# A change to a kernel

A Trainium2 kernel in raw Bass. Each change is traced through the code before it is run; then its result is given, and at the end why.

## The inputs

From the reference program:

~~~python
D_MODEL = 1024
BATCH = 1
SEQ = 1024
DEPTH = 1
CHUNK = 64
Q_BLOCK = 128
D_PLE = 256
D_MIX = D_MODEL
RET_WIDTH = D_MIX // 2
RET_HEADS = 4
RET_HEAD_DIM = RET_WIDTH // RET_HEADS
MLA_HEADS = 4
MLA_NOPE_DIM = 128
MLA_ROPE_DIM = 64
MLA_V_DIM = (D_MIX - RET_WIDTH) // MLA_HEADS
MLA_QK_DIM = MLA_NOPE_DIM + MLA_ROPE_DIM
Q_LORA = 256
KV_LORA = 128
D_FF = -(-8 * D_MODEL // (3 * 256)) * 256
ROPE_BASE = 10000.0
RMS_EPS = 1e-6
GN_EPS = 1e-5
IN_SIZES = (RET_WIDTH, RET_WIDTH, RET_WIDTH, RET_WIDTH, Q_LORA, KV_LORA, MLA_ROPE_DIM)
IN_COLS = sum(IN_SIZES)
IN_SPLITS = tuple(int(v) for v in np.cumsum(IN_SIZES)[:-1])
kernel_name = "hybrid_retention_mla_block"
_drawn_inputs = setup_inputs
def setup_inputs(seed: int = 0) -> dict:
    key = jax.random.key(seed)
    ks = jax.random.split(key, 20)
    f32 = jnp.float32
    def w(k, shape, fan_in):
        return jax.random.normal(k, shape, f32) * (fan_in ** -0.5)
    def gain(k, shape):
        return 1.0 + 0.02 * jax.random.normal(k, shape, f32)
    start = jax.random.randint(ks[2], (BATCH, 1), 0, 4096, dtype=jnp.int32)
    positions = (start + jnp.arange(SEQ, dtype=jnp.int32)[None, :]).astype(jnp.int32)
    return {
        "x": jax.random.normal(ks[0], (BATCH, SEQ, D_MODEL), f32),
        "p": jax.random.normal(ks[1], (DEPTH, BATCH, SEQ, D_PLE), f32),
        "positions": positions,
        "mix_norm_g": gain(ks[3], (DEPTH, D_MODEL)),
        "w_in": w(ks[4], (DEPTH, D_MODEL, IN_COLS), D_MODEL),
        "q_norm_g": gain(ks[5], (DEPTH, Q_LORA)),
        "w_uq": w(ks[6], (DEPTH, Q_LORA, MLA_HEADS * MLA_QK_DIM), Q_LORA),
        "kv_norm_g": gain(ks[7], (DEPTH, KV_LORA)),
        "w_ukv": w(ks[8], (DEPTH, KV_LORA, MLA_HEADS * (MLA_NOPE_DIM + MLA_V_DIM)), KV_LORA),
        "w_o": w(ks[9], (DEPTH, D_MIX, D_MODEL), D_MIX),
        "ffn_norm_g": gain(ks[10], (DEPTH, D_MODEL)),
        "w_ffn_gate": w(ks[11], (DEPTH, D_MODEL, D_FF), D_MODEL),
        "w_ffn_up": w(ks[12], (DEPTH, D_MODEL, D_FF), D_MODEL),
        "w_ffn_down": w(ks[13], (DEPTH, D_FF, D_MODEL), D_FF),
        "ple_norm_g": gain(ks[14], (DEPTH, D_MODEL)),
        "w_ple_gate": w(ks[15], (DEPTH, D_MODEL, D_MODEL), D_MODEL),
        "w_ple_proj": w(ks[16], (DEPTH, D_PLE, D_MODEL), D_PLE),
        "final_norm_g": gain(ks[17], (D_MODEL,)),
    }
def setup_inputs(seed=0):
    import zlib
    import numpy as np
    out = dict(_drawn_inputs(seed))
    spreads = {}
    factors = {'mix_norm_g': 3.549,
     'q_norm_g': 8.0,
     'kv_norm_g': 8.0,
     'ffn_norm_g': 4.538,
     'ple_norm_g': 8.0,
     'final_norm_g': 2.872}
    for name, (base, spread) in spreads.items():
        noise = np.random.default_rng([zlib.crc32(name.encode()), seed]).standard_normal(out[name].shape)
        drawn = base * np.exp(spread * noise) if base else spread * noise
        out[name] = __import__('jax').numpy.asarray(drawn.astype(out[name].dtype))
    for name, factor in factors.items():
        out[name] = (out[name] * factor).astype(out[name].dtype)
    return out
~~~

## The kernel

This version passes the check below. Parts that the changes do not touch are left out, as marked.

~~~python
from contextlib import ExitStack
import numpy as np
import concourse.bass as bass
from concourse import mybir
F32 = mybir.dt.float32
F32R = mybir.dt.float32r
I32 = mybir.dt.int32
ALU = mybir.AluOpType
ACT = mybir.ActivationFunctionType
AXX = mybir.AxisListType.X
P = 128
S = 1024
D = 1024
T = S // P
K = D // P
CHUNK = 64
HEADS = 4
HD = 128
ROPE = 64
QL, KVL = 256, 128
MLA_IN = QL + KVL + ROPE
QK = HD + ROPE
FF = 2816
GROUP = 2
NG = FF // P // GROUP
PLE = 256
HALF = 512
EPS, GN_EPS = 1e-6, 1e-5
SCALE = float(QK) ** -0.5
# ... lines 30 to 35 left out
C_IDENT, C_INV, C_DEC = 0, P, P + 64
# ... lines 37 to 42 left out
    half = HD // 2
# ... lines 44 to 56 left out
def build(nc, t_in, out):
    ctx = ExitStack()
    with ctx:
        def sb(name, shape, dt=F32):
            return ctx.enter_context(nc.sbuf_tensor(name, shape, dt))
        def sem(name):
            return ctx.enter_context(nc.semaphore(name))
        X = sb("X", [P, T * D])
        HTH = sb("HTH", [P, K, S], F32R)
        HTL = sb("HTL", [P, K, S], F32R)
        WF = sb("WF", [P, 20480], F32R)
        RAW = sb("RAW", [P, 4096])
# ... lines 69 to 71 left out
        GB = sb("GB", [P, D])
        GC = sb("GC", [P, QL + KVL])
        POS = sb("POS", [P, T], I32)
        POSF = sb("POSF", [P, T])
        NEGH = sb("NEGH", [P, 16])
# ... lines 77 to 82 stand in the diff
        COS, SIN = TAB[:, 0], TAB[:, 1]
        JUNK = TAB[:, :, :, :].rearrange("p a t n -> p (a t n)")
        RET = X[:, 0:T * HALF].rearrange("p (t n) -> p t n", t=T)
        CKV = X[:, T * HALF:2 * T * HALF].rearrange("p (t n) -> p t n", t=T)
        VALL = CKV
        QDEC = GB[:, HALF:2 * HALF]
        def tmp(a, n):
            return TMP[:, a:a + n]
# ... lines 91 to 111 stand in the diff
        w_hi, w_lo = sem("w_hi"), sem("w_lo")
        s_setup, s_tab, s_sin = sem("s_setup"), sem("s_tab"), sem("s_sin")
        lat_done, ckv_out = sem("lat_done"), sem("ckv_out")
# ... lines 115 to 118 left out
        def raw(m):
            return RAW[:, (m % 4) * 1024:(m % 4) * 1024 + 1024]
        M_LAT, M_RET, M_WO0, M_WO1, M_FFN = 0, 4, 20, 24, 28
        M_PLE = M_FFN + NG * 6
        def arrived(eng, m, more=0):
            eng.wait_ge(s_raw[m % 4], 16 * (m // 4 + 1) + more)
        def split_hi(e, m, dst, src, more=0):
            arrived(e, m, more * 4)
            nc.scalar.copy(dst, src).then_inc(w_hi, 1)
# ... lines 128 to 148 stand in the diff
                if before:
# ... lines 150 to 155 left out
        def norm_squares(e, s, t, col, src, junk):
            nc.scalar.activation(junk, src, ACT.Square, accum_out=ST[:, col + t:col + t + 1]).then_inc(s.squares, 1)
        def norm_rstd(e, s, t, col):
            e.wait_ge(s.squares, t + 1)
            c = ST[:, col + t:col + t + 1]
            r = ST[:, col + 8 + t:col + 9 + t]
            nc.gpsimd.tensor_scalar(c, c, 1.0 / D, EPS, ALU.mult, ALU.add).then_inc(s.mean, 1)
            e.wait_ge(s.mean, t + 1)
            nc.gpsimd.tensor_tensor(r, c, NEGH[:, 0:1], ALU.pow).then_inc(s.rstd, 1)
        def norm_rows(e, s, t, col, src, dst):
# ... lines 166 to 180 stand in the diff
                src = bank(2 * (t % 2) + j).rearrange("p (k n) -> p k n", k=4)
                nc.scalar.copy(HTH[:, 4 * j:4 * j + 4, t * P:t * P + P], src).then_inc(s.hi, 1)
        def turned_lo(e, s, t):
            for j in range(2):
                e.wait_ge(s.hi, 2 * t + j + 1)
                src = bank(2 * (t % 2) + j).rearrange("p (k n) -> p k n", k=4)
                d = slice(t * P, t * P + P)
                nc.vector.tensor_tensor(HTL[:, 4 * j:4 * j + 4, d], src,
                                        HTH[:, 4 * j:4 * j + 4, d].bitcast(F32), ALU.subtract).then_inc(s.lo, 1)
# ... lines 190 to 196 stand in the diff
                            w[:, 2 * m:2 * m + 2, 4 * HALF:4 * HALF + MLA_IN]).then_inc(s_raw[m % 4], 16)
            for t in range(1, 4):
                e.dma_start(X3[:, t, :], t_in["x"][t * P:(t + 1) * P, :]).then_inc(s_x[t], 16)
            e.dma_start(CST[:, C_INV:C_END], t_in["table"][:, C_INV:C_END]).then_inc(s_const, 16)
            e.dma_start(POS[:, :], t_in["positions"]).then_inc(s_const, 16)
# ... lines 202 to 214 stand in the diff
                e.wait_ge(ckv_out, 3 * t + 2)
                q, kv = ST[:, 16 + 2 * t:17 + 2 * t], ST[:, 17 + 2 * t:18 + 2 * t]
                nc.gpsimd.tensor_scalar(q, q, 1.0 / QL, EPS, ALU.mult, ALU.add).then_inc(lat_mean, 1)
                nc.gpsimd.tensor_scalar(kv, kv, 1.0 / KVL, EPS, ALU.mult, ALU.add).then_inc(lat_mean, 1)
                e.wait_ge(lat_mean, 2 * t + 2)
# ... lines 220 to 229 stand in the diff
        def act_1(e):
            def squares(t):
                e.wait_ge(s_x[t % 4], 16 * (t // 4 + 1))
# ... lines 233 to 254 stand in the diff
            e.wait_ge(lat_done, t + 1)
# ... lines 256 to 264 stand in the diff
            ang = COS
            turns = tmp(1536, 512).rearrange("p (t n) -> p t n", t=T)
            def link(i):
                n[0] += 1
# ... lines 269 to 275 stand in the diff
            link(nc.vector.tensor_scalar(turns, ang, 1.0 / TWO_PI, ROUND, ALU.mult, ALU.add))
            link(nc.vector.tensor_scalar(turns, turns, ROUND, None, ALU.subtract))
# ... lines 278 to 282 left out
        def tables_act(e):
            e.wait_ge(s_tab, N_TAB)
            turns = tmp(1536, 512).rearrange("p (t n) -> p t n", t=T)
            nc.scalar.activation(SIN, COS, ACT.Sin).then_inc(s_sin, 1)
# ... lines 287 to 308 stand in the diff
                    latent_rows(e, t - 3)
# ... lines 310 to 316 stand in the diff
                w = table[:, :, 0:64:2].unsqueeze(2).to_broadcast([P, T, 2, 32])
                nc.vector.tensor_tensor(x, z, w, ALU.mult).then_inc(lat_rope, 1)
# ... lines 319 to 323 left out
        def latent_rows(e, t):
            e.wait_ge(lat_rstd, t + 1)
            e.wait_ge(ckv_out, 3 * t + 3)
            for n, (a, b) in enumerate(((0, QL), (QL, QL + KVL))):
                c = CKV[:, t, a:b]
                nc.vector.scalar_tensor_tensor(c, c, ST[:, 32 + 2 * t + n:33 + 2 * t + n], GC[:, a:b],
# ... lines 330 to 344 stand in the diff
        r_scores, r_probs, r_okv = sem("r_scores"), sem("r_probs"), sem("r_okv")
# ... lines 346 to 349 left out
        def Z(u):
            return tmp((u % 4) * 512, 512)
# ... lines 352 to 409 left out
        def act_2(e):
            with e.Fori(0, HEADS * T // UNITS) as i:
                B = i * UNITS
                for s in range(UNITS + 3):
                    if s < UNITS:
                        e.wait_ge(z_proj, B + s + 1)
# ... lines 416 to 423 stand in the diff
                        e.wait_ge(r_scores, B + max(0, u - 1))
                        e.wait_ge(qd_out, B + max(0, u - 1))
                        nc.scalar.copy(QKT[u % 2], bank(B_T, 2 * P)).then_inc(qk_out, 1)
                    if s < UNITS and s % 2 == 0:
                        hh, c = s // T, s % T // 2
                        e.wait_ge(z_proj, B + hh * T)
# ... lines 430 to 437 stand in the diff
                B = i * UNITS
                for s in range(UNITS + 3):
# ... lines 440 to 451 left out
                    if 0 <= u < UNITS:
# ... lines 453 to 457 left out
                        e.wait_ge(gn_rows, B + u + 1)
# ... lines 459 to 468 stand in the diff
                e.wait_ge(rot, B * 3)
# ... lines 470 to 476 stand in the diff
                        ab = AB.rearrange("p (x g n) -> p x g n", x=2, g=4)
# ... lines 478 to 500 left out
                    if 0 <= u < UNITS:
# ... lines 502 to 513 left out
                        nc.vector.tensor_scalar(ON[u % 2], bank(B_O[u % 2], P), ST[:, 64:65], ST[:, 66:67],
                                                ALU.subtract, ALU.mult).then_inc(gn_rows, 1)
                    if s < UNITS and s % 2 == 0:
# ... lines 517 to 525 stand in the diff
# ... lines 526 to 544 left out
        QA, QB, QRF = ([tmp(a, 256), tmp(a + 256, 256)] for a in (0, 512, 1024))
        QS = [tmp(2048, 512), tmp(2560, 512)]
        PT = [tmp(2048, 1024), tmp(3072, 1024)]
        VH = GB[:, :].rearrange("p (t n) -> p t n", t=T)
# ... lines 549 to 653 left out
            def turn(t):
                e.wait_ge(b_qs, 2 * t + 2)
                if t < 4:
                    e.wait_ge(lat_lo, T)
                else:
                    e.wait_ge(b_qr, t - 3)
                for h in range(HEADS):
                    last = nc.tensor.transpose(PS[:, t % 4, h * P:h * P + P], QS[t % 2][:, h * P:h * P + P], ident)
                last.then_inc(b_turn, 1)
# ... lines 663 to 733 left out
            def turn(t):
                e.wait_ge(a_prob, h * T + t + 1)
                e.wait_ge(a_pt, h * T + t)
                for j in range(t + 1):
                    last = nc.tensor.transpose(PS[:, 4 + j // 4, (j % 4) * P:(j % 4) * P + P],
                                               tmp((t % 2) * 1024 + j * P, P), ident)
                last.then_inc(a_turn, 1)
# ... lines 741 to 887 left out
        f_s, f_w_hi, f_w_lo, f_prod = sem("f_s"), sem("f_w_hi"), sem("f_w_lo"), sem("f_prod")
        f_dup, f_p5, f_u4, f_c22 = sem("f_dup"), sem("f_p5"), sem("f_u4"), sem("f_c22")
        f_silu0, f_silu1, f_h0, f_h1 = sem("f_silu0"), sem("f_silu1"), sem("f_h0"), sem("f_h1")
# ... lines 891 to 893 left out
        d_hi, d_lo, f_down, f_added = sem("d_hi"), sem("d_lo"), sem("f_down"), sem("f_added")
        NB = FF // P
        HID = nc.dram_tensor("hid", (FF, S), F32, kind="Internal").ap()
# ... lines 897 to 1014 left out
        def turn_rows(s, i):
            b = 2 * (i % 2)
            for k in range(K):
                last = nc.tensor.transpose(PS[:, b + k // 4, (k % 4) * P:(k % 4) * P + P],
                                           tmp(2048 + (i % 2) * 1024 + k * P, P), ident)
            last.then_inc(s.turned, 1)
        def ffn_squares(e, i):
            t = ORD[i]
            e.wait_ge(o_added, T + i + 1)
            if i:
# ... lines 1025 to 1038 stand in the diff
            x = X3[:, t, lo:lo + n]
            nc.vector.tensor_tensor(x, x, src, ALU.add).then_inc(done, 1)
# ... lines 1041 to 1105 left out
        def dve_4(e):
# ... lines 1107 to 1139 left out
            for half in range(2):
                for i in range(T):
# ... lines 1142 to 1147 left out
                    if half == 0 and i in (3, 5):
                        which = (i - 3) // 2
                        e.wait_ge(f_w_hi, 7 if which else 3)
                        nc.vector.tensor_tensor(z_part(which, 1, 0, 1024), raw_gu(0, 1024 * which, 1024),
                                                z_part(which, 0, 0, 1024).bitcast(F32),
                                                ALU.subtract).then_inc(f_w_lo, 3 + which)
                    if half == 1:
                        if i >= 1:
                            if i == 1:
                                e.wait_ge(s_gain, 32)
                            rows_x(e, n_ffn, i - 1, ORD[i - 1], 48)
                        if i >= 2:
                            if i % 2:
# ... lines 1161 to 1233 left out
        def sp_5(e):
# ... lines 1235 to 1250 left out
            for g in range(1, NG):
# ... lines 1252 to 1257 stand in the diff
                if n < 2:
                    e.wait_ge(s_h0, 16 * (r + 1))
                    e.wait_ge(s_h1, 16 * (r + 1))
                src = HID if n < 2 else t_in["w_ffn_down"]
# ... lines 1262 to 1316 left out
        def act_block(e, j):
# ... lines 1318 to 1337 left out
            e.wait_ge(f_h0, j)
            nc.scalar.activation(SILU0, a, ACT.Silu).then_inc(f_silu0, 1)
# ... lines 1340 to 1345 stand in the diff
            if more:
                weight_hi(e, j + 1, "S4")
                weight_hi(e, j + 1, "A22")
        def dve_block(e, j):
# ... lines 1350 to 1377 left out
            e.wait_ge(s_h1, 16 * j)
# ... lines 1379 to 1384 stand in the diff
        def pool_5(e):
            for j in range(2, NB):
# ... lines 1387 to 1395 left out
        def down_hi(e, g, n):
            e.wait_ge(s_d[n], 16 * (g + 1))
            if g == 0:
                e.wait_ge(f_prod, upto(NB - 1, "S2" if n < 2 else "S3"))
            elif g < 3:
                e.wait_ge(f_prod, 7 * NB)
            else:
                e.wait_ge(f_down, 16 * (g - 1))
            nc.scalar.copy(down_part(g, n, 0), raw(n)).then_inc(d_hi, 1)
        def down_lo(e, g, n):
            e.wait_ge(d_hi, 4 * g + n + 1)
            nc.vector.tensor_tensor(down_part(g, n, 1), raw(n), down_part(g, n, 0).bitcast(F32),
                                    ALU.subtract).then_inc(d_lo, 1)
        def pe_down(e, g, more=None):
            e.wait_ge(d_lo, 4 * g + 4)
            for t in range(T):
                for half in range(2):
# ... lines 1413 to 1416 left out
                    for jj in range(GROUP):
# ... lines 1418 to 1421 left out
                        last = nc.tensor.matmul(dst, h_l, w_h, start=False, stop=(jj == GROUP - 1))
                    last.then_inc(f_down, 1)
                if more:
                    more(t)
# ... lines 1426 to 1445 stand in the diff
                e.wait_ge(f_added, 16 * (g - 1) + n + 1)
            add_x(e, bank(4 + (16 * g + n) % 4), n // 2, (n % 2) * HALF, HALF, f_added)
# ... lines 1448 to 1455 stand in the diff
                for n in range(16):
# ... lines 1457 to 1466 stand in the diff
        PTP = [WF[:, c:c + 2048].rearrange("p (k n) -> p k n", k=2) for c in (8192, 10240)]
        GATE_AT = ((0, 4096), (12288, 0))
        SIG = [JUNK[:, 0:HALF], JUNK[:, HALF:2 * HALF]]
        def piece_at(z):
            if z < 2:
# ... lines 1472 to 1516 stand in the diff
            return PS[:, 5 + 2 * (t % 2), 0:2 * P].rearrange("p (k n) -> p k n", k=2)
        def act_6(e):
            def p_high(t):
                e.wait_ge(p_turned, t + 1)
                if t == 0:
# ... lines 1522 to 1546 stand in the diff
            piece_hi(e, 8)
            piece_hi(e, 9)
# ... lines 1549 to 1562 left out
        def dve_6(e):
            def p_low(t):
                e.wait_ge(p_hi, t + 1)
                nc.vector.tensor_tensor(p_part(t, 1), p_bank(t), p_part(t, 0).bitcast(F32),
# ... lines 1567 to 1594 stand in the diff
# ... lines 1595 to 1597 left out
            out_rows(e, T - 1)
        def out_rows(e, t):
            if t == 0:
                e.wait_ge(s_gain, 64)
                e.wait_ge(e_lo, 10)
            if t >= 4:
# ... lines 1604 to 1628 stand in the diff
                    for k in range(2):
                        last = nc.tensor.transpose(PS[:, 5 + 2 * (u % 2), k * P:k * P + P], PIN[:, t, k * P:k * P + P], ident)
                    last.then_inc(p_turned, 1)
                    e.wait_ge(n_ple.lo, 2 * t + 2)
                for kh in range(2):
                    e.wait_ge(e_lo, 2 + 4 * half + 2 * kh + 2)
                    for k in range(4):
# ... lines 1636 to 1639 left out
# ... lines 1640 to 1645 stand in the diff
                    for n, (x, y) in enumerate(((0, 0), (0, 1), (1, 0))):
                        a = PW + 2048 * k + 1024 * y + HALF * half
# ... lines 1648 to 1655 stand in the diff
# ... lines 1656 to 1698 left out
def kernel(x, p, positions, mix_norm_g, w_in, q_norm_g, w_uq, kv_norm_g, w_ukv, w_o,
# ... lines 1700 to 1704 left out
    arrays = {
        "x": np.asarray(x)[0],
        "p": np.asarray(p)[0, 0],
        "positions": np.asarray(positions).reshape(T, P).T,
        "w_in": np.asarray(w_in)[0], "w_uq": np.asarray(w_uq)[0], "w_ukv": np.asarray(w_ukv)[0],
# ... lines 1710 to 1718 stand in the diff
    maps, t_in = {}, {}
# ... lines 1720 to 1722 left out
        t_in[name] = nc.dram_tensor("in_" + name, a.shape, mybir.dt.from_np(a.dtype), kind="ExternalInput").ap()
# ... lines 1724 to 1727 left out
~~~

## The check

Each version is built for the chip and then run in the instruction-level simulator with its race detector on. The run must end, and the outputs must be finite and agree with the reference within bounds. A version can fail by a data race, a semaphore race, a deadlock, NaN or inf, wrong values, a read of memory that it has not written, or a refusal by the build. The simulator fills memory that was never written with NaN and refuses most reads of bytes that still belong to an earlier tile.

## Change 1, to the kernel above

~~~diff
--- before.py
+++ after.py
@@ -77,6 +77,7 @@
         PIH = sb("PIH", [P, 1])
         GNE = sb("GNE", [P, 1])
         ST = sb("ST", [P, 128])
+        GK = sb("GK", [P, 3 * K])
         PS = ctx.enter_context(nc.psum_tensor("PS", [P, 8, HALF], F32))
         ident = CST[:, C_IDENT:C_IDENT + P]
         X3 = X[:, :].rearrange("p (t n) -> p t n", t=T)
@@ -91,21 +92,22 @@
         def bank(b, n=HALF):
             return PS[:, b, 0:n]
         class Norm:
-            def __init__(self, name, turned=True, split=True):
+            def __init__(self, name, rows=True, turned=True, split=True):
                 self.squares = sem(name + "_squares")
                 self.mean = sem(name + "_mean")
                 self.rstd = sem(name + "_rstd")
-                self.normed = sem(name + "_normed")
+                if rows:
+                    self.normed = sem(name + "_normed")
                 if turned:
                     self.turned = sem(name + "_turned")
                 if split:
                     self.hi = sem(name + "_hi")
                     self.lo = sem(name + "_lo")
-        n_mix, n_ple = Norm("mix"), Norm("ple")
+        n_mix, n_ple = Norm("mix", rows=False), Norm("ple", rows=False)
         n_ffn, n_out = Norm("ffn", split=False), Norm("final", turned=False, split=False)
         s_decay = sem("s_decay")
         s_att = sem("s_att")
-        s_ident, s_const, s_gain = sem("s_ident"), sem("s_const"), sem("s_gain")
+        s_ident, s_const, s_gain, s_gk = sem("s_ident"), sem("s_const"), sem("s_gain"), sem("s_gk")
         s_x = [sem(f"s_x{i}") for i in range(4)]
         s_raw = [sem(f"s_raw{i}") for i in range(4)]
         s_rawb = [sem(f"s_rawb{i}") for i in range(4)]
@@ -128,21 +130,27 @@
         def split_lo(e, m, dst, hi, src, more=0):
             e.wait_ge(w_hi, m + 1 + more)
             nc.vector.tensor_tensor(dst, src, hi.bitcast(F32), ALU.subtract).then_inc(w_lo, 1)
-        def granule_hi(e, g, c, m, n=HALF, more=0):
+        def granule_hi(e, g, c, m):
             a = g * 8192 + c * 1024
-            src, dst = raw(m), WF[:, a:a + 1024]
-            if n < HALF:
-                src = src[:, 0:2 * n].rearrange("p (k n) -> p k n", k=2)
-                dst = dst.rearrange("p (k n) -> p k n", k=2)[:, :, 0:n]
-            split_hi(e, m, dst, src, more)
-        def granule_lo(e, g, c, m, n=HALF, more=0):
+            split_hi(e, m, WF[:, a:a + 1024], raw(m))
+        def granule_lo(e, g, c, m):
             a = g * 8192 + c * 1024
-            src, hi, dst = raw(m), WF[:, a:a + 1024], WF[:, a + 4096:a + 5120]
-            if n < HALF:
-                src = src[:, 0:2 * n].rearrange("p (k n) -> p k n", k=2)
-                hi = hi.rearrange("p (k n) -> p k n", k=2)[:, :, 0:n]
-                dst = dst.rearrange("p (k n) -> p k n", k=2)[:, :, 0:n]
-            split_lo(e, m, dst, hi, src, more)
+            split_lo(e, m, WF[:, a + 4096:a + 5120], WF[:, a:a + 1024], raw(m))
+        def gained_hi(dst, src, gain):
+            return nc.scalar.activation(dst, src, ACT.Copy, scale=gain)
+        def gained_lo(dst, src, hi, gain):
+            return nc.vector.scalar_tensor_tensor(dst, src, gain, hi.bitcast(F32), ALU.mult, ALU.subtract)
+        def mixed_hi(gains, g, c, src, n=HALF):
+            for i in range(2):
+                a = g * 8192 + c * 1024 + i * HALF
+                last = gained_hi(WF[:, a:a + n], src[:, i * n:i * n + n], gains[:, 2 * c + i:2 * c + i + 1])
+            last.then_inc(w_hi, 1)
+        def mixed_lo(gains, g, c, src, n=HALF):
+            for i in range(2):
+                a = g * 8192 + c * 1024 + i * HALF
+                last = gained_lo(WF[:, a + 4096:a + 4096 + n], src[:, i * n:i * n + n], WF[:, a:a + n],
+                                 gains[:, 2 * c + i:2 * c + i + 1])
+            last.then_inc(w_lo, 1)
         def product(dst, tile, slot, n=HALF, before=None):
             tok = slice(tile * P, tile * P + P)
             for k in range(K):
@@ -166,15 +174,15 @@
             e.wait_ge(s.rstd, t + 1)
             r = ST[:, col + 8 + t:col + 9 + t]
             nc.vector.scalar_tensor_tensor(dst, src, r, GB[:, :], ALU.mult, ALU.mult).then_inc(s.normed, 1)
-        def norm_turn(e, s, t):
-            e.wait_ge(s.normed, t + 1)
+        def norm_turn(e, s, t, src):
             if t >= 2:
                 e.wait_ge(s.lo, 2 * t - 2)
             b = 2 * (t % 2)
             for k in range(K):
-                last = nc.tensor.transpose(PS[:, b + k // 4, (k % 4) * P:(k % 4) * P + P],
-                                           tmp(2048 + (t % 2) * 1024 + k * P, P), ident)
+                last = nc.tensor.transpose(PS[:, b + k // 4, (k % 4) * P:(k % 4) * P + P], src[:, k * P:k * P + P], ident)
             last.then_inc(s.turned, 1)
+        def rstd_of(col, t):
+            return ST[:, col + 8 + t:col + 9 + t]
         def turned_hi(e, s, t):
             e.wait_ge(s.turned, t + 1)
             for j in range(2):
@@ -190,7 +198,8 @@
         def sp_1(e):
             e.dma_start(X3[:, 0, :], t_in["x"][0:P, :]).then_inc(s_x[0], 16)
             e.dma_start(ident, t_in["table"][:, C_IDENT:C_IDENT + P]).then_inc(s_ident, 16)
-            e.dma_start(GB[:, :], t_in["mix_norm_g"].partition_broadcast(P)).then_inc(s_gain, 16)
+            e.dma_start(GK[:, 0:K], t_in["mix_gain"]).then_inc(s_gk, 16)
+            e.dma_start(GK[:, 2 * K:3 * K], t_in["ple_gain"]).then_inc(s_gk, 16)
             w = t_in["w_in"].rearrange("(k p) n -> p k n", p=P)
             for m in range(4):
                 e.dma_start(raw(m)[:, 0:2 * MLA_IN].rearrange("p (k n) -> p k n", k=2),
@@ -202,13 +211,15 @@
             e.dma_start(GC[:, 0:QL], t_in["q_norm_g"].partition_broadcast(P)).then_inc(s_const, 16)
             e.dma_start(GC[:, QL:QL + KVL], t_in["kv_norm_g"].partition_broadcast(P)).then_inc(s_const, 16)
             for t in range(4, T):
-                e.wait_ge(n_mix.normed, t - 3)
+                e.wait_ge(n_mix.turned, t - 3)
+                e.wait_ge(n_mix.squares, t - 3)
                 e.dma_start(X3[:, t % 4, :], t_in["x"][t * P:(t + 1) * P, :]).then_inc(s_x[t % 4], 16)
         def pool_setup(e):
             nc.gpsimd.memset(NEGH[:, :], -0.5).then_inc(s_setup, 1)
             nc.gpsimd.memset(PIH[:, :], float(np.pi / 2)).then_inc(s_setup, 1)
             nc.gpsimd.memset(GNE[:, :], GN_EPS).then_inc(s_setup, 1)
-            e.wait_ge(s_setup, 3)
+            nc.gpsimd.memset(GK[:, K:2 * K], 1.0).then_inc(s_setup, 1)
+            e.wait_ge(s_setup, 4)
         def pool_1(e):
             pool_setup(e)
             def latent_rstd(t):
@@ -220,10 +231,9 @@
                 nc.gpsimd.tensor_tensor(ST[:, 32 + 2 * t:34 + 2 * t], ST[:, 16 + 2 * t:18 + 2 * t], NEGH[:, 0:2],
                                         ALU.pow).then_inc(lat_rstd, 1)
             norm_rstd(e, n_mix, 0, 0)
-            norm_rstd(e, n_mix, 1, 0)
-            for t in range(T):
-                if t + 2 < T:
-                    norm_rstd(e, n_mix, t + 2, 0)
+            for t in range(T):
+                if t + 1 < T:
+                    norm_rstd(e, n_mix, t + 1, 0)
                 if t >= 1:
                     latent_rstd(t - 1)
             latent_rstd(T - 1)
@@ -233,22 +243,25 @@
                 if t:
                     e.wait_ge(n_mix.squares, t)
                 norm_squares(e, n_mix, t, 0, X3[:, t % 4, :], tmp(0, 1024))
+            e.wait_ge(s_gk, 32)
+            for c in range(4):
+                arrived(e, c)
+                mixed_hi(GK, 0, c, raw(c), MLA_IN)
+                if c == 0:
+                    turned_hi(e, n_mix, 0)
             squares(0)
-            for c in range(4):
-                granule_hi(e, 0, c, c, MLA_IN)
-            squares(1)
-            for t in range(T):
-                turned_hi(e, n_mix, t)
-                if t + 2 < T:
-                    squares(t + 2)
+            for t in range(T):
+                if t + 1 < T:
+                    turned_hi(e, n_mix, t + 1)
+                    squares(t + 1)
                 if t >= 1:
                     latent_out(e, t - 1)
                 if t >= 4:
+                    arrived(e, M_RET + t - 4)
                     e.wait_ge(s_rawb[t - 4], 16)
-                    granule_hi(e, 1, t - 4, M_RET + t - 4)
+                    mixed_hi(GK, 1, t - 4, raw(t))
                 if t == 3:
                     tables_act(e)
-            e.wait_ge(n_mix.normed, T)
             e.dma_start(QDEC, t_in["query_decay"]).then_inc(s_decay, 16)
             latent_out(e, T - 1)
         def latent_out(e, t):
@@ -256,9 +269,12 @@
             b = PS[:, 4 + t % 2]
             if t:
                 e.wait_ge(ckv_out, 3 * t)
-            nc.scalar.activation(SINK_Q, b[:, 0:QL], ACT.Square, accum_out=ST[:, 16 + 2 * t:17 + 2 * t]).then_inc(ckv_out, 1)
-            nc.scalar.activation(SINK_KV, b[:, QL:QL + KVL], ACT.Square, accum_out=ST[:, 17 + 2 * t:18 + 2 * t]).then_inc(ckv_out, 1)
-            nc.scalar.copy(CKV[:, t, 0:MLA_IN], b[:, 0:MLA_IN]).then_inc(ckv_out, 1)
+            e.wait_ge(n_mix.rstd, t + 1)
+            r = rstd_of(0, t)
+            nc.scalar.activation(SINK_Q, b[:, 0:QL], ACT.Square, scale=r, accum_out=ST[:, 16 + 2 * t:17 + 2 * t]).then_inc(ckv_out, 1)
+            nc.scalar.activation(SINK_KV, b[:, QL:QL + KVL], ACT.Square, scale=r,
+                                 accum_out=ST[:, 17 + 2 * t:18 + 2 * t]).then_inc(ckv_out, 1)
+            nc.scalar.activation(CKV[:, t, 0:MLA_IN], b[:, 0:MLA_IN], ACT.Copy, scale=r).then_inc(ckv_out, 1)
         SINK_Q, SINK_KV = tmp(1024, QL), tmp(1280, KVL)
         def tables_dve(e):
             n = [0]
@@ -269,7 +285,7 @@
                 i.then_inc(s_tab, 1)
                 e.wait_ge(s_tab, n[0])
             e.wait_ge(s_const, 16 * 4)
-            e.wait_ge(s_setup, 2)
+            e.wait_ge(s_setup, 4)
             link(nc.vector.tensor_copy(POSF[:, :], POS[:, :]))
             link(nc.vector.tensor_tensor(ang, POSF[:, :].unsqueeze(2).to_broadcast([P, T, 64]),
                                          CST[:, C_INV:C_INV + 64].unsqueeze(1).to_broadcast([P, T, 64]), ALU.mult))
@@ -287,22 +303,19 @@
             e.wait_ge(s_sin, 1)
             nc.scalar.activation(COS, turns, ACT.Sin, bias=PIH[:, 0:1], scale=-1.0).then_inc(s_sin, 1)
         def dve_1(e):
-            def rows(t):
-                if t == 0:
-                    e.wait_ge(s_gain, 16)
-                if t >= 2:
-                    e.wait_ge(n_mix.turned, t - 1)
-                norm_rows(e, n_mix, t, 0, X3[:, t % 4, :], tmp(2048 + (t % 2) * 1024, 1024))
-            rows(0)
+            def weights_lo(g, c, n=HALF):
+                m = g * M_RET + c
+                e.wait_ge(w_hi, m + 1)
+                mixed_lo(GK, g, c, raw(m), n)
             for c in range(4):
-                granule_lo(e, 0, c, c, MLA_IN)
-            rows(1)
-            for t in range(T):
-                turned_lo(e, n_mix, t)
-                if t + 2 < T:
-                    rows(t + 2)
+                weights_lo(0, c, MLA_IN)
+                if c == 0:
+                    turned_lo(e, n_mix, 0)
+            for t in range(T):
+                if t + 1 < T:
+                    turned_lo(e, n_mix, t + 1)
                 if t >= 4:
-                    granule_lo(e, 1, t - 4, M_RET + t - 4)
+                    weights_lo(1, t - 4)
                 if t == 2:
                     tables_dve(e)
                 if t >= 3:
@@ -310,7 +323,6 @@
             for t in range(T - 3, T):
                 latent_rows(e, t)
             e.wait_ge(s_sin, 2)
-            e.wait_ge(n_mix.turned, T)
             z = CKV[:, :, QL + KVL:MLA_IN].rearrange("p t (h n) -> p t h n", h=2)
             a4, b4 = (tmp(c, 512).rearrange("p (t h n) -> p t h n", t=T, h=2) for c in (3072, 3584))
             for x, table in ((a4, COS), (b4, SIN)):
@@ -330,15 +342,19 @@
                                                ALU.mult, ALU.mult).then_inc(lat_rows, 1)
         def pe_1(e):
             e.wait_ge(s_ident, 16)
-            norm_turn(e, n_mix, 0)
+            def turn(t):
+                e.wait_ge(s_x[t % 4], 16 * (t // 4 + 1))
+                norm_turn(e, n_mix, t, X3[:, t % 4, :])
+            turn(0)
             for t in range(T):
                 if t + 1 < T:
-                    norm_turn(e, n_mix, t + 1)
+                    turn(t + 1)
                 e.wait_ge(n_mix.lo, 2 * t + 2)
                 if t >= 2:
                     e.wait_ge(ckv_out, 3 * (t - 1))
                 product(bank(4 + t % 2, MLA_IN), t, 0, MLA_IN,
                         (lambda k: e.wait_ge(w_lo, k // 2 + 1)) if t == 0 else None).then_inc(lat_done, 1)
+        s_hcon = sem("s_hcon")
         z_proj, z_out = sem("z_proj"), sem("z_out")
         rot_ab, rot = sem("rot_ab"), sem("rot")
         qk_turned, qk_out, qd_out = sem("qk_turned"), sem("qk_out"), sem("qd_out")
@@ -416,8 +432,9 @@
                         e.wait_ge(r_done, B + max(0, s - 3))
                         e.wait_ge(r_okv, B + max(0, s - 3))
                         b = PS[:, 4 + s % 2]
-                        nc.scalar.copy(Z(s)[:, 0:3 * P], b[:, 0:3 * P]).then_inc(z_out, 1)
-                        nc.scalar.activation(Z(s)[:, 3 * P:4 * P], b[:, 3 * P:4 * P], ACT.Silu).then_inc(z_out, 1)
+                        r = rstd_of(0, s % T)
+                        nc.scalar.activation(Z(s)[:, 0:3 * P], b[:, 0:3 * P], ACT.Copy, scale=r).then_inc(z_out, 1)
+                        nc.scalar.activation(Z(s)[:, 3 * P:4 * P], b[:, 3 * P:4 * P], ACT.Silu, scale=r).then_inc(z_out, 1)
                     u = s - 1
                     if 0 <= u < UNITS:
                         e.wait_ge(qk_turned, B + u + 1)
@@ -430,8 +447,8 @@
                         piece_m = M_RET + 4 + 4 * hh + c
                         e.wait_ge(s_raw[c], 16 * (piece_m // 4 + 1) + i * 32)
                         e.wait_ge(s_rawb[c], 16 * (hh + 2) + i * 32)
-                        a = hh * 8192 + c * 1024
-                        nc.scalar.copy(WF[:, a:a + 1024], RAW[:, c * 1024:(c + 1) * 1024]).then_inc(w_hi, 1)
+                        e.wait_ge(s_hcon, i * 3 + 3)
+                        mixed_hi(GK if hh == 0 else HGAIN, hh, c, RAW[:, c * 1024:(c + 1) * 1024])
         def pool_2(e):
             e.wait_ge(s_const, 16 * 4)
             with e.Fori(0, HEADS * T // UNITS) as i:
@@ -459,10 +476,10 @@
                         hcol = i * 2 * HD + (u // T) * HD
                         nc.gpsimd.tensor_tensor(RET[:, u % T, bass.ds(hcol, HD)], ON[u % 2],
                                                 Z(u)[:, 3 * P:4 * P], ALU.mult).then_inc(r_done, 1)
-        HCON = sb("HCON", [P, 2 * 2])
+        HCON = sb("HCON", [P, 4 + K])
         HDEC = [HCON[:, 0:1], HCON[:, 1:2]]
         HCD = [HCON[:, 2:3], HCON[:, 3:4]]
-        s_hcon = sem("s_hcon")
+        HGAIN = HCON[:, 4:4 + K]
         def dve_2(e):
             with e.Fori(0, HEADS * T // UNITS) as i:
                 B = i * UNITS
@@ -470,7 +487,10 @@
                 e.wait_ge(r_state, B)
                 nc.vector.tensor_copy(HCON[:, 0:2], CST[:, bass.ds(i * 2 + C_KDEC, 2)]).then_inc(s_hcon, 1)
                 nc.vector.tensor_copy(HCON[:, 2:4], CST[:, bass.ds(i * 2 + C_CDEC, 2)]).then_inc(s_hcon, 1)
-                e.wait_ge(s_hcon, i * 2 + 2)
+                e.wait_ge(w_hi, M_RET + 4 + i * 8)
+                e.wait_ge(w_lo, M_RET + 4 + i * 8)
+                nc.vector.tensor_copy(HGAIN, GK[:, bass.ds(i * K, K)]).then_inc(s_hcon, 1)
+                e.wait_ge(s_hcon, i * 3 + 3)
                 for s in range(UNITS + 3):
                     if s < UNITS:
                         z = Z(s)[:, 0:2 * P].rearrange("p (g n) -> p g n", g=4)
@@ -517,9 +537,7 @@
                         hh, c = s // T, s % T // 2
                         e.wait_ge(z_proj, B + hh * T)
                         e.wait_ge(w_hi, M_RET + 4 + 4 * hh + c + 1 + i * 8)
-                        a = hh * 8192 + c * 1024
-                        nc.vector.tensor_tensor(WF[:, a + 4096:a + 5120], RAW[:, c * 1024:(c + 1) * 1024],
-                                                WF[:, a:a + 1024].bitcast(F32), ALU.subtract).then_inc(w_lo, 1)
+                        mixed_lo(GK if hh == 0 else HGAIN, hh, c, RAW[:, c * 1024:(c + 1) * 1024])
         lat_turned, lat_hi, lat_lo = sem("lat_turned"), sem("lat_hi"), sem("lat_lo")
         b_w, b_w_lo, b_v, b_v_out = sem("b_w"), sem("b_w_lo"), sem("b_v"), sem("b_v_out")
         b_q, b_ab, b_rot, b_qs, b_turn, b_qr = (sem("b_q"), sem("b_ab"), sem("b_rot"), sem("b_qs"),
@@ -1025,14 +1043,6 @@
                 e.wait_ge(n_ffn.squares, i)
             nc.scalar.activation(HTH[:, :, t * P:t * P + P], X3[:, t, :].rearrange("p (k n) -> p k n", k=K), ACT.Square,
                                  accum_out=ST[:, 48 + i:49 + i]).then_inc(n_ffn.squares, 1)
-        def squares_x(e, s, i, t, col, ready, count):
-            e.wait_ge(ready, count)
-            if i:
-                e.wait_ge(s.squares, i)
-            if i >= 2:
-                e.wait_ge(s.turned, i - 1)
-            nc.scalar.activation(tmp(2048 + (i % 2) * 1024, 1024), X3[:, t, :], ACT.Square,
-                                 accum_out=ST[:, col + i:col + i + 1]).then_inc(s.squares, 1)
         def rows_x(e, s, i, t, col):
             norm_rows(e, s, i, col, X3[:, t, :], tmp(2048 + (i % 2) * 1024, 1024))
         def add_x(e, src, t, lo, n, done):
@@ -1252,6 +1262,8 @@
                 for n in range(4):
                     e.wait_ge(d_lo, 4 * (g - 1) + n + 1)
                     sp_down(e, g, (n,))
+                if g <= 6:
+                    sp_piece(e, g - 1)
         def sp_down(e, g, which):
             for n in which:
                 r = 2 * g + n % 2
@@ -1340,6 +1352,9 @@
             if more:
                 weight_hi(e, j + 1, "A12")
                 weight_hi(e, j + 1, "S3")
+            else:
+                for n in range(4):
+                    down_hi(e, 0, n)
             e.wait_ge(f_prod, upto(j, "S4"))
             e.wait_ge(f_h1, j)
             nc.scalar.activation(SILU1, y, ACT.Silu).then_inc(f_silu1, 1)
@@ -1379,6 +1394,9 @@
             nc.vector.tensor_tensor(H1, SILU1, SUM5, ALU.mult).then_inc(f_h1, 1)
             if more:
                 weight_lo(e, j + 1, "S4")
+            else:
+                for n in range(4):
+                    down_lo(e, 0, n)
             hidden_0(j)
             if more:
                 weight_lo(e, j + 1, "A22")
@@ -1426,20 +1444,22 @@
         def pe_5(e):
             for j in range(1, NB):
                 pe_block(e, j)
-            e.wait_ge(f_h0, NB)
             e.wait_ge(f_silu0, NB)
             for g in range(NG - 1):
                 pe_down(e, g)
             def turn(t):
-                if t >= 2:
-                    ple_turn(e, t - 2)
+                if t in (4, 6):
+                    ple_turn(e, t // 2 - 2)
             pe_down(e, NG - 1, more=turn)
+            ple_turn(e, 2)
         def act_5(e):
             for j in range(1, NB):
                 act_block(e, j)
-            for g in range(NG):
+            for g in range(1, NG):
                 for n in range(4):
                     down_hi(e, g, n)
+                if 2 <= g <= 7:
+                    piece_hi(e, g - 2)
         def add_down(e, g, n):
             e.wait_ge(f_down, 16 * g + n + 1)
             if g >= 1:
@@ -1448,8 +1468,6 @@
         def dve_5(e):
             for j in range(1, NB):
                 dve_block(e, j)
-            for n in range(4):
-                down_lo(e, 0, n)
             e.wait_ge(n_ffn.normed, T)
             e.wait_ge(o_added, 2 * T)
             for g in range(NG - 1):
@@ -1457,10 +1475,12 @@
                     add_down(e, g, n)
                     if n % 4 == 1:
                         down_lo(e, g + 1, n // 4)
+                if 3 <= g <= 6:
+                    piece_lo(e, g - 1)
         s_p, p_turned, p_hi, p_lo = sem("s_p"), sem("p_turned"), sem("p_hi"), sem("p_lo")
         s_e = [sem(f"s_e{i}") for i in range(4)]
         e_hi, e_lo, g_kh = sem("e_hi"), sem("e_lo"), sem("g_kh")
-        g_done, g_sig, g_mul, g_added = sem("g_done"), sem("g_sig"), sem("g_mul"), sem("g_added")
+        g_gate, g_done, g_sig, g_mul, g_added = sem("g_gate"), sem("g_done"), sem("g_sig"), sem("g_mul"), sem("g_added")
         s_out = [sem(f"s_out{i}") for i in range(4)]
         PW = 16384
         PIN = tmp(0, 2048).rearrange("p (t n) -> p t n", t=T)
@@ -1472,45 +1492,72 @@
                 return PW + 2048 * z, 1024
             half, c = (z - 2) // 4, (z - 2) % 4
             return GATE_AT[half][c // 2] + 1024 * (c % 2), 2048
+        def piece_raw(z):
+            return tmp(2048 + 1024 * (z % 2), 1024) if z < 6 else raw(z)
         def piece_hi(e, z):
             a, _ = piece_at(z)
             e.wait_ge(s_e[z % 4], 16 * (z // 4 + 1))
-            nc.scalar.copy(WF[:, a:a + 1024], raw(z)).then_inc(e_hi, 1)
-        def piece_lo(e, z, engine):
+            if z == 0:
+                e.wait_ge(f_prod, 7 * NB)
+            if z < 2:
+                nc.scalar.copy(WF[:, a:a + 1024], piece_raw(z)).then_inc(e_hi, 1)
+                return
+            for i in range(2):
+                last = gained_hi(WF[:, a + i * HALF:a + i * HALF + HALF], piece_raw(z)[:, i * HALF:i * HALF + HALF],
+                                 piece_gain(z, i))
+            last.then_inc(e_hi, 1)
+        def piece_gain(z, i):
+            k = 2 * K + 2 * ((z - 2) % 4) + i
+            return GK[:, k:k + 1]
+        def piece_lo(e, z):
             a, n = piece_at(z)
             e.wait_ge(e_hi, z + 1)
-            engine.tensor_tensor(WF[:, a + n:a + n + 1024], raw(z), WF[:, a:a + 1024].bitcast(F32),
-                                 ALU.subtract).then_inc(e_lo, 1)
+            if z < 2:
+                nc.gpsimd.tensor_tensor(WF[:, a + n:a + n + 1024], piece_raw(z), WF[:, a:a + 1024].bitcast(F32),
+                                        ALU.subtract).then_inc(e_lo, 1)
+                return
+            if z == 2:
+                e.wait_ge(e_lo, 2)
+            for i in range(2):
+                b = a + i * HALF
+                last = gained_lo(WF[:, b + n:b + n + HALF], piece_raw(z)[:, i * HALF:i * HALF + HALF], WF[:, b:b + HALF],
+                                 piece_gain(z, i))
+            last.then_inc(e_lo, 1)
+        def sp_piece(e, z):
+            if z < 2:
+                e.wait_ge(f_h0, NB)
+                e.wait_ge(f_h1, NB)
+                e.dma_start(piece_raw(z), t_in["w_ple_proj"][z * P:(z + 1) * P, :]).then_inc(s_e[z % 4], 16)
+                return
+            if z < 6:
+                e.wait_ge(e_lo, z - 1)
+            else:
+                e.wait_ge(d_lo, 4 * NG)
+            half, c = (z - 2) // 4, (z - 2) % 4
+            w = t_in["w_ple_gate"].rearrange("(k p) n -> p k n", p=P)
+            e.dma_start(piece_raw(z).rearrange("p (k n) -> p k n", k=2),
+                        w[:, 2 * c:2 * c + 2, half * HALF:(half + 1) * HALF]).then_inc(s_e[z % 4], 16)
         def sp_6(e):
             e.wait_ge(s_h0, 16 * NB)
             e.wait_ge(s_h1, 16 * NB)
             e.dma_start(PIN, t_in["p"].rearrange("(t p) n -> p t n", p=P)).then_inc(s_p, 16)
+            for z in range(6, 10):
+                sp_piece(e, z)
             e.wait_ge(f_w_lo, 7 * NB)
-            e.dma_start(GB[:, :], t_in["ple_norm_g"].partition_broadcast(P)).then_inc(s_gain, 16)
-            w = t_in["w_ple_gate"].rearrange("(k p) n -> p k n", p=P)
-            for z in range(10):
-                if z < 4:
-                    e.wait_ge(d_lo, 4 * (NG - 1) + z + 1)
-                else:
-                    e.wait_ge(e_lo, z - 3)
-                if z < 2:
-                    e.dma_start(raw(z), t_in["w_ple_proj"][z * P:(z + 1) * P, :]).then_inc(s_e[z % 4], 16)
-                else:
-                    half, c = (z - 2) // 4, (z - 2) % 4
-                    e.dma_start(raw(z).rearrange("p (k n) -> p k n", k=2),
-                                w[:, 2 * c:2 * c + 2, half * HALF:(half + 1) * HALF]).then_inc(s_e[z % 4], 16)
-            e.wait_ge(n_ple.normed, T)
             e.dma_start(GB[:, :], t_in["final_norm_g"].partition_broadcast(P)).then_inc(s_gain, 16)
             for t in range(T):
                 e.wait_ge(n_out.normed, t + 1)
                 e.dma_start(out[t * P:(t + 1) * P, :], raw(t)).then_inc(s_out[t % 4], 16)
             for c in range(4):
                 e.wait_ge(s_out[c], 16 * T // 4)
+        def ple_squares(e, t):
+            e.wait_ge(f_added, 16 * (NG - 1) + 2 * t + 2)
+            if t:
+                e.wait_ge(n_ple.squares, t)
+            norm_squares(e, n_ple, t, 48, X3[:, t, :], tmp(2048, 1024))
         def ple_turn(e, t):
-            e.wait_ge(n_ple.normed, t + 1)
-            if t >= 2:
-                e.wait_ge(n_ple.lo, 2 * t - 2)
-            turn_rows(n_ple, t)
+            e.wait_ge(f_added, 16 * (NG - 1) + 2 * t + 2)
+            norm_turn(e, n_ple, t, X3[:, t, :])
         def p_part(t, y):
             return PTP[y][:, :, t * P:t * P + P]
         def p_bank(t):
@@ -1522,25 +1569,25 @@
                     e.wait_ge(f_down, 16 * NG)
                 nc.scalar.copy(p_part(t, 0), p_bank(t)).then_inc(p_hi, 1)
             def sigmoid(u):
-                e.wait_ge(g_done, u + 1)
+                e.wait_ge(g_gate, u + 1)
+                if u < T:
+                    e.wait_ge(n_ple.rstd, u + 1)
                 if u >= 2:
                     e.wait_ge(g_added, u - 1)
-                nc.scalar.activation(SIG[u % 2], bank(4 + 2 * (u % 2)), ACT.Sigmoid).then_inc(g_sig, 1)
-            for z in range(6):
-                if z == 0:
-                    e.wait_ge(f_prod, 7 * NB)
-                piece_hi(e, z)
-            for t in range(T):
-                squares_x(e, n_ple, t, t, 48, f_added, 16 * (NG - 1) + 2 * t + 2)
-                if t >= 2:
-                    turned_hi(e, n_ple, t - 2)
+                nc.scalar.activation(SIG[u % 2], bank(4 + 2 * (u % 2)), ACT.Sigmoid,
+                                     scale=rstd_of(48, u % T)).then_inc(g_sig, 1)
+            for t in range(T):
+                ple_squares(e, t)
+                if t in (5, 7):
+                    turned_hi(e, n_ple, (t - 5) // 2)
+            turned_hi(e, n_ple, 2)
             for t in range(T):
                 p_high(t)
-                if t < 2:
-                    turned_hi(e, n_ple, T - 2 + t)
+                if 1 <= t <= 5:
+                    turned_hi(e, n_ple, t + 2)
                 if t >= 1:
                     sigmoid(t - 1)
-                if t == 2:
+                if t == 6:
                     piece_hi(e, 6)
                     piece_hi(e, 7)
             e.wait_ge(g_kh, 1)
@@ -1567,28 +1614,28 @@
                                         ALU.subtract).then_inc(p_lo, 1)
             def gated(u):
                 e.wait_ge(g_sig, u + 1)
+                e.wait_ge(g_done, u + 1)
                 nc.vector.tensor_tensor(SIG[u % 2], SIG[u % 2], bank(5 + 2 * (u % 2)), ALU.mult).then_inc(g_mul, 1)
-            e.wait_ge(s_gain, 48)
+                e.wait_ge(g_mul, u + 1)
+                x = X3[:, u % T, (u // T) * HALF:(u // T) * HALF + HALF]
+                nc.vector.tensor_tensor(x, x, SIG[u % 2], ALU.add).then_inc(g_added, 1)
             for t in range(T):
                 add_down(e, NG - 1, 2 * t)
                 add_down(e, NG - 1, 2 * t + 1)
-                if t >= 1:
-                    rows_x(e, n_ple, t - 1, t - 1, 48)
-                if t >= 3:
-                    turned_lo(e, n_ple, t - 3)
-            rows_x(e, n_ple, T - 1, T - 1, 48)
-            turned_lo(e, n_ple, T - 3)
+                if t in (5, 7):
+                    turned_lo(e, n_ple, (t - 5) // 2)
+            turned_lo(e, n_ple, 2)
             for t in range(T):
                 p_low(t)
-                if t < 2:
-                    turned_lo(e, n_ple, T - 2 + t)
+                if 1 <= t <= 5:
+                    turned_lo(e, n_ple, t + 2)
                 if t >= 1:
                     gated(t - 1)
-                if t == 2:
-                    piece_lo(e, 6, nc.vector)
-                    piece_lo(e, 7, nc.vector)
-            piece_lo(e, 8, nc.vector)
-            piece_lo(e, 9, nc.vector)
+                if t == 6:
+                    piece_lo(e, 6)
+                    piece_lo(e, 7)
+            piece_lo(e, 8)
+            piece_lo(e, 9)
             for t in range(T):
                 gated(T - 1 + t)
                 if t >= 2:
@@ -1604,25 +1651,20 @@
                 e.wait_ge(s_out[t % 4], 16)
             norm_rows(e, n_out, t, 96, X3[:, t, :], raw(t))
         def pool_6(e):
-            for z in range(6):
-                piece_lo(e, z, nc.gpsimd)
+            for z in range(2):
+                piece_lo(e, z)
             for t in range(T):
                 norm_rstd(e, n_ple, t, 48)
-            for u in range(2 * T):
-                half, t = u // T, u % T
-                e.wait_ge(g_mul, u + 1)
-                x = X3[:, t, half * HALF:(half + 1) * HALF]
-                nc.gpsimd.tensor_tensor(x, x, SIG[u % 2], ALU.add).then_inc(g_added, 1)
-                if u >= T + 1:
-                    norm_rstd(e, n_out, t - 1, 96)
-            norm_rstd(e, n_out, T - 1, 96)
+            for t in range(T):
+                norm_rstd(e, n_out, t, 96)
         def pe_6(e):
-            e.wait_ge(f_added, 16 * NG)
             e.wait_ge(s_p, 16)
             for u in range(2 * T):
                 half, t = u // T, u % T
                 tok = slice(t * P, t * P + P)
                 gate, emb = bank(4 + 2 * (u % 2)), bank(5 + 2 * (u % 2))
+                if u < 2:
+                    e.wait_ge(f_added, 16 * NG - 2 + 2 * u)
                 if u >= 2:
                     e.wait_ge(g_mul, u - 1)
                 if half == 0:
@@ -1640,6 +1682,7 @@
                         last = nc.tensor.matmul(gate, HTL[:, 4 * kh + k, tok], w_h, start=False, stop=(kh + k == 4))
                     if u == T - 1 and kh == 0:
                         last.then_inc(g_kh, 1)
+                last.then_inc(g_gate, 1)
                 if half == 0:
                     e.wait_ge(p_lo, t + 1)
                 for k in range(2):
@@ -1648,8 +1691,8 @@
                         last = nc.tensor.matmul(emb, PTP[x][:, k, tok], WF[:, a:a + HALF],
                                                 start=(k + n == 0), stop=(k * n == 2))
                 last.then_inc(g_done, 1)
-                if u < 2:
-                    ple_turn(e, T - 2 + u)
+                if u < 5:
+                    ple_turn(e, u + 3)
         block = ctx.enter_context(nc.Block())
         @block.sync
         def _(sp):
@@ -1710,9 +1753,9 @@
         "w_o": np.asarray(w_o)[0], "w_ffn_gate": np.asarray(w_ffn_gate)[0],
         "w_ffn_up": np.asarray(w_ffn_up)[0], "w_ffn_down": np.asarray(w_ffn_down)[0],
         "w_ple_gate": np.asarray(w_ple_gate)[0], "w_ple_proj": np.asarray(w_ple_proj)[0],
-        "mix_norm_g": np.asarray(mix_norm_g)[0], "q_norm_g": np.asarray(q_norm_g)[0],
+        "mix_gain": np.asarray(mix_norm_g)[0].reshape(K, P).T, "q_norm_g": np.asarray(q_norm_g)[0],
         "kv_norm_g": np.asarray(kv_norm_g)[0], "ffn_norm_g": np.asarray(ffn_norm_g)[0],
-        "ple_norm_g": np.asarray(ple_norm_g)[0], "final_norm_g": np.asarray(final_norm_g),
+        "ple_gain": np.asarray(ple_norm_g)[0].reshape(K, P).T, "final_norm_g": np.asarray(final_norm_g),
         "table": table, "query_decay": query_decay,
     }
     nc = bacc.Bacc("TRN2", target_bir_lowering=False, num_devices=1, dynamic_dma_scratch_size=1024)
~~~

### Trace

1. The hunks, in order.
   - New SBUF tile `GK` [P, 24].
   - `Norm` gains `rows`; `n_mix` and `n_ple` lose `normed`. New semaphore `s_gk`.
   - `granule_*` are reduced; `gained_*` and `mixed_*` are added and write `WF` with a per-partition gain.
   - `norm_turn` transposes a given source into banks 0 to 3; `rstd_of` is added.
   - `sp_1`: the `GB` load from `mix_norm_g` with `s_gain` +16 goes; two `GK` loads arrive on `s_gk`. The `X3` refill waits change.
   - `pool_setup`: ones in `GK[:, K:2*K]`, count 4.
   - `pool_1`, `act_1`, `latent_out`, `dve_1`, `pe_1`: raw rows are turned and rstd is applied on evacuation.
   - `act_2`, `dve_2`: rstd scale on `Z`; gains through `HGAIN`, `s_hcon` three per trip.
   - Phase 5: `sp_piece`, `piece_hi` and `piece_lo` move earlier; `down_hi` and `down_lo` for group 0 move into the last block.
   - Phase 6: the `GB` load of `ple_norm_g` with `s_gain` +16 goes; the `s_gain` 48 wait goes; sigmoid takes scale; `gated` adds on DVE; `g_gate` is new.
   - Host: `mix_gain` and `ple_gain` as [128, 8].

2. Gain layout. `reshape(K, P).T` puts the gain of row k*128+p at [p, k]. The weight is viewed as `"(k p) n -> p k n"`, and `mixed_hi` uses column 2*c+i for the k = 2c+i half. For c=3, i=1 this is column 7, the last of eight. `piece_gain` gives 2*8+2*3+1 = 23, inside 24. The layouts agree. `GK` is written by two DMAs, and ACT waits `s_gk` 32, the full sum of both. DVE reads `GK` only after `w_hi` from ACT.

3. Phase 1 start: can ACT, DVE and PE block one another? PE `turn(0)` needs `s_x[0]` and `s_ident`. ACT scales piece 0, then `turned_hi(0)`. DVE does `weights_lo(0,0)` after `w_hi` 1, then `turned_lo(0)`. PE `turn(1)` has no `lo` wait; then `lo` 2 and `w_lo` 1 to 4 arrive from ACT and DVE. At t=1, `turn(2)` waits `lo` 2, met. This starts without a cycle.

4. X refill. For t=4, `sp_1` waits `n_mix.turned` 1 and `n_mix.squares` 1: both readers of slot 0, PE and ACT, are finished. For t=7 the counts are 4, covering row block 3. `squares(t)` occurs after `turned_hi(t)` on ACT, and neither needs block t+4. The refill is ordered.

5. rstd in `latent_out`: `e.wait_ge(n_mix.rstd, t + 1)`. Pool does `norm_rstd(0)` and then t+1 before `latent_rstd(t-1)`. At t=0, `norm_rstd(1)` needs squares 2, which ACT issues before `latent_out(0)`. `latent_rstd(0)` runs after `norm_rstd(2)`, which needs `squares(2)`; ACT issues that before `latent_out(1)`. The chain advances. Columns 8 to 15 are outside the latent columns 16 to 47 and the group-norm columns, which lie within 64 to 73, so `act_2` still finds them.

6. `HGAIN`. Trip 0 waits `w_hi` and `w_lo` 8: four latent pieces plus four head pieces. Each trip adds eight of each (sixteen steps, even ones), so trip 1 waits 16. The copy takes `GK[:, 0:8]` on trip 0 and `GK[:, 8:16]`, the ones, on trip 1. In trip 1 the `hh == 1` piece has index 4+4+4+8 = 20 = `M_WO0`, a `w_o` piece that must not be scaled. ACT waits `s_hcon` i*3+3, that is 3 and 6. The values fit.

7. `s_gain`, from which two producers were removed. Before the change the printed producers are `mix_norm_g` (+16, `sp_1`), `ple_norm_g` (+16, `sp_6`) and `final_norm_g` (+16, `sp_6`); the load of the FFN gain is in lines left out. The consumers were 16 in `dve_1`, 32 in `dve_4`, 48 in `dve_6`, 64 in `out_rows`. That ladder has one DMA per rung, so the unseen FFN load contributes 16. If it gave more, the old wait for 48 would have passed before the `ple_norm_g` load landed.

8. Were the remaining consumers lowered? The diff deletes the waits for 16 and 48. In `dve_4` the line `e.wait_ge(s_gain, 32)` before `rows_x(e, n_ffn, i - 1, ORD[i - 1], 48)` is printed outside every hunk, and so is `e.wait_ge(s_gain, 64)` in `out_rows`. Both stand unchanged.

9. Counting afterwards: the FFN load brings `s_gain` to 16. The only other printed increment is the `final_norm_g` load, to 32. Can it arrive while DVE waits at half 1, i=1? That load is in `sp_6`, behind `e.wait_ge(f_w_lo, 7 * NB)`, the `sp_piece` calls for z=6 to 9 with `e.wait_ge(d_lo, 4 * NG)`, and `e.wait_ge(s_h0, 16 * NB)`. `d_lo` is incremented only by `down_lo` on DVE, from `dve_block` of the last block and `dve_5`, which come after `dve_4`. DVE waits for 32, SP waits for DVE. Neither proceeds.

10. Even past that, the wait for 64 in `out_rows` could not be met: 16 + 16 = 32 is the total. The Trainium skill's hang page names an unsatisfiable semaphore wait as a usual cause of a kernel-level hang.

11. Remaining places, briefly. `ple_turn` at u=0 turns block 3 into banks 2 and 3 and waits `n_ple.lo` 4, supplied by `turned_lo(1)`. `gated` writes `SIG` and then waits `g_mul` before reading it for the add, and `sigmoid` waits `g_added` u-1 before reusing the slot. `sp_piece(0)` writes `tmp(2048, 1024)` after `f_h0` and `f_h1` NB; the full list of readers of that range is in lines left out. These all lie after the DVE wait of step 9.

12. Weighing: the phase 1 and 2 edits trace as ordered. The count of `s_gain` is short on every schedule, and the first wait to starve is the 32 in `dve_4`, with SP's final load behind DVE's own later work. The run is expected to stop there with engines waiting for ever; any later race would not be reached.

Verdict before the run: it deadlocks (chance of passing: 3 in 100).

### Result

The version deadlocked.

~~~text
DeadlockException: Deadlock detected!
simulate(): machine quiescent with 27 timeline(s) still parked — deadlock:
  core 0 I-1080: parked on SemWait { wait: SyncWait { sync_type: semaphore, id: 112, ant_name: Some("ffn_squares"), wait_mode: sem_ge_imm, wait_value: Some(3), wait_reg: None }, receive_overhead_ns: 35 }
  core 0 I-189: parked on SemWait { wait: SyncWait { sync_type: semaphore, id: 221, ant_name: Some("f_h0"), wait_mode: sem_ge_imm, wait_value: Some(1), wait_reg: None }, receive_overhead_ns: 0 }
  core 0 I-2239: parked on SemWait { wait: SyncWait { sync_type: semaphore, id: 203, ant_name: Some("o_added"), wait_mode: sem_ge_imm, wait_value: Some(11), wait_reg: None }, receive_overhead_ns: 4 }
  core 0 I-4492: parked on SemWait { wait: SyncWait { sync_type: semaphore, id: 125, ant_name: Some("s_gain"), wait_mode: sem_ge_imm, wait_value: Some(32), wait_reg: None }, receive_overhead_ns: 11 }
  core 0 I-8017: parked on SemWait { wait: SyncWait { sync_type: semaphore, id: 115, ant_name: Some("ffn_normed"), wait_mode: sem_ge_imm, wait_value: Some(1), wait_reg: None }, receive_overhead_ns: 29 }
[cut]
~~~

## Trying a fix

Steps 8 to 10 found it: I-4492 is the DVE wait for `s_gain` 32 in `dve_4`, while the removed `mix_norm_g` and `ple_norm_g` loads leave 16 and then 32. Both surviving thresholds, 32 and 64, need lowering; the load of the FFN gain is likely the first 16.

~~~diff
--- before.py
+++ after.py
@@ -1165,5 +1165,5 @@
                         if i >= 1:
                             if i == 1:
-                                e.wait_ge(s_gain, 32)
+                                e.wait_ge(s_gain, 16)
                             rows_x(e, n_ffn, i - 1, ORD[i - 1], 48)
                         if i >= 2:
@@ -1646,5 +1646,5 @@
         def out_rows(e, t):
             if t == 0:
-                e.wait_ge(s_gain, 64)
+                e.wait_ge(s_gain, 32)
                 e.wait_ge(e_lo, 10)
             if t >= 4:
~~~

DVE now passes at 16 with the FFN gain in `GB`, and `out_rows` passes at 32 with the final gain. The final load stays behind `d_lo` 4 * NG, after the FFN rows, so neither count can be filled by the wrong DMA. The risk is what the hang hid: the earlier `down_hi` and `down_lo` of group 0, and pieces placed in `tmp(2048, 1024)` beside readers in left-out lines. The visible chains of phases 5 and 6 trace as ordered, so a pass is more likely than not. Chance of passing: 70 in 100.

The patched version passed the check.

The run confirms that lowering both thresholds removes the deadlock, and that the rest of the change then passes in the simulator; the patched version was not run on a chip. The patch cures the fault: each wait again stands for the arrival of its own gain in `GB`. It gives up no overlap and no part of the change. That the first 16 comes from the FFN gain load rests on a left-out line, as the try says with "likely".

## Why change 1 failed

The rule is that a `wait_ge` needs increments that can reach its count; it comes from the code, and step 10 gives what the Trainium skill's page on hangs says of it. Before the change, four loads of `GB`, one for each rung of 16, protected these waits. Removing two loads meant that the later rungs had to come down with them. A chip would hang too.

The trace in hindsight. The forecast was right. Steps 7 to 9 decided it: the removed producers, the unchanged wait in `dve_4`, and the last load behind DVE's own later work. Step 10's second short wait was not reached in the failing run, because the first wait stopped everything before it; the patched version has it lowered too, so no run tested that hunk alone.

Step 7 rested on the left-out FFN load, which the ladder of counts, the parked wait and the pass support. Step 11's left-out readers are settled for the simulator by the patched version.

To carry over. When a change removes an instruction that increments a semaphore, recount every wait that counted that increment, including those in lines the diff does not show.
